# A change to a kernel

A Trainium2 kernel in raw Bass. Each change is traced through the code before it is run; then its result is given, and at the end why.

## The inputs

From the reference program:

~~~python
D_MODEL = 1024
BATCH = 1
SEQ = 512
DEPTH = 2
CHUNK = 64
N_META = 16
Q_BLOCK = 128
N_MIXERS = 3
NEG_INF = -1e30
REL_BUCKETS = 32
REL_MAX_DIST = 128
REL_HEADS = 16
D_FF = 2816
A_HEADS = 8
A_HD = 64
A_VD = 2 * A_HD
B_HEADS = 16
B_Q_RANK = 256
B_KV_RANK = 256
B_VD = 64
IDX_HEADS = 8
IDX_DIM = 64
TOPK_MAX = 256
C_Q_HEADS = 16
C_KV_HEADS = 2
C_GROUP = C_Q_HEADS // C_KV_HEADS
C_HD = 64
WINDOW = 128
WINDOW_CHUNKS = -(-WINDOW // CHUNK)
C_BEHIND = WINDOW_CHUNKS * CHUNK
DEPTH_2 = 1
HEAD_DIM = 64
ATTN_PATTERNS = ((128, 1), (512, 4), (2048, 16))
N_PATTERNS = 3
HEADS_PER_PATTERN = 4
N_ATTN_HEADS = N_PATTERNS * HEADS_PER_PATTERN
ATTN_WIDTH = N_ATTN_HEADS * HEAD_DIM
ATTN_OUT_WIDTH = HEADS_PER_PATTERN * HEAD_DIM
N_KEYS = ATTN_PATTERNS[0][0] // ATTN_PATTERNS[0][1] + 1
REL_MAX_DIST_2 = 2048
SSM_GROUP = 16
SSM_STATE = 64
SSM_WIDTH = 512
SSM_GROUPS = SSM_WIDTH // SSM_GROUP
DT_MIN = 1e-3
DT_MAX = 1e-1
MEM_LEN = 256
XATTN_HEADS = 4
XATTN_HEAD_DIM = 128
def setup_inputs(seed=0):
    out = dict(first_inputs(seed))
    for name, value in second_inputs(seed + 1).items():
        if name != "x":
            out[name + "_2"] = value
    return out
def setup_inputs(seed=0):
    import zlib
    import numpy as np
    out = dict(_drawn_inputs(seed))
    spreads = {}
    factors = {'a_lambda': 3.415,
     'b_q_norm': 8.0,
     'ffn1_norm_2': 8.0,
     'mix_norm_2': 8.0,
     'ssm_a_re_2': 64.0,
     'ssm_a_im_2': 35.472,
     'ssm_log_dt_2': 41.12,
     'ssm_b_re_2': 52.808,
     'ssm_b_im_2': 50.616,
     'ssm_c_re_2': 51.896,
     'ssm_c_im_2': 50.04,
     'mem_norm_2': 8.0,
     'ffn2_norm_2': 24.288,
     'final_norm_2': 7.944,
     'rel_table_2': 3.618}
    for name, (base, spread) in spreads.items():
        noise = np.random.default_rng([zlib.crc32(name.encode()), seed]).standard_normal(out[name].shape)
        drawn = base * np.exp(spread * noise) if base else spread * noise
        out[name] = __import__('jax').numpy.asarray(drawn.astype(out[name].dtype))
    for name, factor in factors.items():
        out[name] = (out[name] * factor).astype(out[name].dtype)
    return out
~~~

## The kernel

This version passes the check below. Parts that the changes do not touch are left out, as marked.

~~~python
import math
from contextlib import ExitStack
import numpy as np
import concourse.bass as bass
from concourse import mybir
F32 = mybir.dt.float32
F32R = mybir.dt.float32r
I32 = mybir.dt.int32
ALU = mybir.AluOpType
ACT = mybir.ActivationFunctionType
AX = mybir.AxisListType
P = 128
D = 1024
KC = D // P
META = 16
SEQ = 512
TOK = META + SEQ
CHUNK = 64
F_FF = 2816
FC = F_FF // P
HEADS = 16
BUCKETS = 32
# ... lines 23 to 38 left out
BIAS_LEN = TOK + P - 1
# ... lines 40 to 43 left out
def folded(ap, n):
    return ap.rearrange("p (a c) -> p a c", a=len(split_tokens(n)))
def build(nc, x_t, meta_t, mem_t, bias_onehot, dil_onehot, rel_bias, dil_table, gains, wi, wo, w_out,
# ... lines 47 to 49 left out
    with top:
        def sb(ctx, name, shape, dt=F32):
            return ctx.enter_context(nc.sbuf_tensor(name, shape, dt))
        retired = []
        def sems(ctx, names):
            got = [ctx.enter_context(nc.semaphore(n)) for n in names.split()]
            with nc.Block() as block:
                @block.gpsimd
                def _(pool):
                    for s in retired:
                        pool.sem_clear(s)
                    for s in got:
                        pool.sem_inc(s, 1)
            retired.clear()
            ctx.callback(retired.extend, got)
            return got
        acc = top.enter_context(nc.psum_tensor("acc", [P, 8, 512], F32))
        h = sb(top, "h", [P, KC, TOK])
        ident = sb(top, "ident", [P, P])
        ones = sb(top, "ones", [P, P])
        ones64 = sb(top, "ones64", [P, P])
        gain = sb(top, "gain", [P, 11, KC])
        eps_t = sb(top, "eps_t", [P, 1])
# ... lines 73 to 77 left out
        bias_there = top.enter_context(nc.semaphore("bias_there"))
        dil_there = top.enter_context(nc.semaphore("dil_there"))
        with ExitStack() as st:
# ... lines 81 to 90 left out
            with nc.Block() as block:
                @block.sync
                def _(sp):
# ... lines 94 to 106 left out
                    sp.dma_start(near_rows, bass.AP(dil_dram.tensor, 0, [[DIL_LEN, SLOTS], [0, P], [1, D0]])
                                 ).then_inc(dil_there, 16)
                    for g in range(2):
                        sp.dma_start(wide_rows[g], bass.AP(dil_dram.tensor, (4 + 4 * g) * DIL_LEN + D0 + g * D1,
                                                           [[DIL_LEN, SLOTS], [0, P], [1, D1]])
                                     ).then_inc(dil_there, 16)
                    sp.wait_ge(moved, 49)
                @block.gpsimd
                def _(pool):
                    pool.memset(ones[:, :], 1.0)
                    pool.memset(eps_t[:, :], EPS)
                    pool.memset(ident[:, :], 0.0).then_inc(zeroed, 1)
                    pool.wait_ge(zeroed, 2)
                    pool.affine_select(out=ident[:, :], in_=ident[:, :], compare_op=ALU.not_equal, fill=1.0,
                                       base=0, pattern=[[-1, P]], channel_multiplier=1)
                @block.vector
                def _(dve):
# ... lines 124 to 128 left out
                    for n, (a, w) in enumerate(cuts_b):
                        dve.wait_ge(vec_mm, 1 + n + 1)
                        dve.tensor_copy(bias_v[:, a:a + w], acc[0:HEADS, n, 0:w]).then_inc(vec_ev, 1)
                    for n, (a, w) in enumerate(cuts_d):
# ... lines 133 to 135 left out
                def _(pe):
                    pe.wait_ge(loaded, 65)
                    pe.wait_ge(filled, 2)
                    for n, (a, w) in enumerate(cuts_b):
                        pe.matmul(acc[0:HEADS, n, 0:w], table[:, :], onehot[:, a:a + w],
                                  start=True, stop=True).then_inc(vec_mm, 1)
                    for n, (a, w) in enumerate(cuts_d):
                        pe.matmul(acc[0:12, len(cuts_b) + n, 0:w], d_table[:, :], d_onehot[:, a:a + w],
                                  start=True, stop=True).then_inc(vec_mm, 1)
        def norm_stage(g, tag, src, at, n, dst=None, hi=None, lo=None, chunks=KC):
            with ExitStack() as st:
                sq = sb(st, tag + "sq", [P, 2, n])
                std = sb(st, tag + "std", [P, n])
                rstd = sb(st, tag + "rstd", [P, n])
                y = sb(st, tag + "y", [P, 2, n]) if dst is None else None
                squared, summed, rooted, normed, rounded, halved = sems(
                    st, " ".join(tag + s for s in ("squared", "summed", "rooted", "normed", "rounded", "halved")))
                pieces = split_tokens(n)
                wide = n // len(pieces)
                with nc.Block() as block:
                    @block.scalar
                    def _(act):
                        for c in range(chunks):
                            if c >= 2:
                                act.wait_ge(summed, 1 + c - 1)
                            act.activation(sq[:, c % 2, :], src[:, c, at:at + n], ACT.Square).then_inc(squared, 1)
                        act.wait_ge(summed, 1 + chunks)
                        act.activation(folded(std[:, :], n), acc[:, 0:len(pieces), 0:wide], ACT.Sqrt,
                                       scale=1.0 / (chunks * P), bias=eps_t[:, :]).then_inc(rooted, 1)
                        if dst is None:
                            for c in range(chunks):
                                act.wait_ge(normed, 1 + c + 1)
                                act.activation(hi[:, c, :], y[:, c % 2, :], ACT.Copy).then_inc(rounded, 1)
                    @block.tensor
                    def _(pe):
                        for c in range(chunks):
                            pe.wait_ge(squared, 1 + c + 1)
                            for b, (a, w) in enumerate(pieces):
                                last = pe.matmul(acc[:, b, 0:w], ones[:, :], sq[:, c % 2, a:a + w],
                                                 start=c == 0, stop=c == chunks - 1)
                            last.then_inc(summed, 1)
                    @block.vector
                    def _(dve):
                        dve.wait_ge(rooted, 2)
                        dve.reciprocal(rstd[:, :], std[:, :])
                        dve.drain()
                        for c in range(chunks):
                            if dst is not None:
                                dve.scalar_tensor_tensor(dst[:, c, :], src[:, c, at:at + n], gain[:, g, c:c + 1],
                                                         rstd[:, :], ALU.mult, ALU.mult)
                                continue
                            if c >= 2:
                                dve.wait_ge(halved, 1 + c - 1)
                            dve.scalar_tensor_tensor(y[:, c % 2, :], src[:, c, at:at + n], gain[:, g, c:c + 1],
                                                     rstd[:, :], ALU.mult, ALU.mult).then_inc(normed, 1)
                            if c >= 1:
                                dve.wait_ge(rounded, 1 + c)
                                dve.tensor_tensor(lo[:, c - 1, :], y[:, (c - 1) % 2, :],
                                                  hi[:, c - 1, :].bitcast(F32), ALU.subtract).then_inc(halved, 1)
                        if dst is None:
                            c = chunks - 1
                            dve.wait_ge(rounded, 1 + chunks)
                            dve.tensor_tensor(lo[:, c, :], y[:, c % 2, :], hi[:, c, :].bitcast(F32),
                                              ALU.subtract).then_inc(halved, 1)
        def ffn_stage(layer, g, tag, at, n):
            pieces = split_tokens(n)
# ... lines 202 to 368 stand in the diff
                w = sb(st, tag + "w", [P, 2, KC * P])
                w0, w1, mm, added = sems(st, " ".join(tag + s for s in "w0 w1 mm added".split()))
                landed = [w0, w1]
                with nc.Block() as block:
                    @block.sync
                    def _(sp):
                        for b in range(2):
                            sp.dma_start(w[:, b, :], w_dram[b]).then_inc(landed[b], 16)
                        with sp.Fori(0, KC // 2 - 1) as i:
                            for b in range(2):
                                sp.wait_ge(mm, 1 + 2 * i + b + 1)
                                sp.dma_start(w[:, b, :], w_dram[bass.ds(2 * i + b + 2, 1)].rearrange(
                                    "a p n -> p (a n)")).then_inc(landed[b], 16)
                    @block.tensor
                    def _(pe):
                        with pe.Fori(0, KC // 2) as i:
                            for b in range(2):
                                pe.wait_ge(landed[b], 1 + 16 * (i + 1))
                                pe.wait_ge(added, 1 + 2 * i + b)
                                for q, (t0, wd) in enumerate(pieces):
                                    for k in range(KC):
                                        last = pe.matmul(acc[:, 2 * b + q, 0:wd], w[:, b, k * P:(k + 1) * P],
                                                         src[:, k, t0:t0 + wd], start=k == 0, stop=k == KC - 1)
                                last.then_inc(mm, 1)
                    @block.vector
                    def _(dve):
                        dve.sem_inc(added, 1)
                        with dve.Fori(0, KC // 2) as i:
                            for b in range(2):
                                dve.wait_ge(mm, 1 + 2 * i + b + 1)
                                for q, (t0, wd) in enumerate(pieces):
                                    hv = h[:, bass.ds(2 * i + b, 1), at + t0:at + t0 + wd].rearrange(
                                        "p o c -> p (o c)")
                                    last = dve.tensor_tensor(hv, acc[:, 2 * b + q, 0:wd], hv, ALU.add)
                                last.then_inc(added, 1)
        def load_bias(block_eng, bw, sem_):
            block_eng.wait_ge(bias_there, 16)
            block_eng.dma_start(bw[:, :, :], bass.AP(bias_rows.tensor, P - 1,
# ... lines 407 to 413 left out
        def diff_stage():
            tiles = [META_TILE] + REAL_TILES
            NT = len(tiles)
            with ExitStack() as st:
                xn = sb(st, "a_xn", [P, KC, TOK])
                norm_stage(1, "a_n_", h, 0, TOK, dst=xn)
# ... lines 420 to 423 left out
        def diff_heads(st, xn, o, tiles, NT):
# ... lines 425 to 427 left out
            sq = sb(st, "a_sq", [P, 2, TOK])
            std = sb(st, "a_std", [P, 2, TOK])
            rstd = sb(st, "a_rstd", [P, 2, TOK])
# ... lines 431 to 446 left out
            (c_in, c_bw, c_dot, c_exp, landed, proj, squared, summed, rooted, qk_ready, v_ready, scored, logits,
             expd, weighed, turned, pt_ready, pv_mm, oh_part, oh_sq, oh_sum, oh_root, o_done) = sems(
# ... lines 449 to 451 left out
            wv = w[:, :].rearrange("p (k c) -> p k c", k=KC)
            pieces = split_tokens(TOK)
            np_ = len(pieces)
            wide = TOK // np_
            flat = acc[:, :, :].rearrange("p b c -> p (b c)")
            BANK = 512
            with nc.Block() as block:
                @block.sync
                def _(sp):
                    sp.dma_start(lam_in[:, :, :], bass.AP(a_lambda.tensor, 0, [[0, P], [64, 4], [1, 64]])
                                 ).then_inc(c_in, 16)
                    sp.dma_start(g_qk[:, :], a_qk_gain).then_inc(c_in, 16)
                    sp.dma_start(g_sub[:, :], a_subln).then_inc(c_in, 16)
                    sp.dma_start(w[:, :], a_qkv[0]).then_inc(landed, 16)
                    load_bias(sp, bw, c_bw)
                    with sp.Fori(1, A_HEADS) as hd:
                        sp.wait_ge(proj, 1 + 3 * hd)
                        sp.dma_start(w[:, :], a_qkv[bass.ds(hd, 1)].rearrange("a p n -> p (a n)")
                                     ).then_inc(landed, 16)
# ... lines 471 to 534 left out
                def _(act):
                    act.wait_ge(c_dot, 2)
                    act.activation(lam_exp[:, :], lam_dot[:, :], ACT.Exp).then_inc(c_exp, 1)
                    def exps(hd, t):
# ... lines 539 to 541 left out
                        for m in range(2):
                            last = act.activation(e[0:P, m, 0:keys], lg[0:P, m, 0:keys], ACT.Exp,
                                                  bias=nmx[0:P, m:m + 1], accum_out=den[0:P, m:m + 1])
                        last.then_inc(expd, 1)
                    with act.Fori(0, A_HEADS) as hd:
# ... lines 547 to 554 left out
                        for s in range(2):
                            act.wait_ge(summed, 1 + 2 * hd + s + 1)
                            act.wait_ge(o_done, 1 + hd)
                            act.activation(folded(std[:, s, :], TOK), acc[:, 6:6 + np_, 0:wide], ACT.Sqrt,
                                           scale=1.0 / 64, bias=eps_t[:, :]).then_inc(rooted, 1)
# ... lines 560 to 576 left out
                        act.activation(folded(std[:, 0, :], TOK), acc[:, 6:6 + np_, 0:wide], ACT.Sqrt,
                                       scale=1.0 / P, bias=eps_t[:, :]).then_inc(oh_root, 1)
# ... lines 579 to 660 left out
        def latents(st, xn, qn, ckv, ckv_t, g_lat, kidx, widx, qidx):
# ... lines 662 to 664 left out
            sq = sb(st, "b_sq", [P, 5, TOK])
            std = sb(st, "b_std", [P, 3, TOK])
            rstd = sb(st, "b_rstd", [P, 3, TOK])
# ... lines 668 to 670 left out
            pieces = split_tokens(TOK)
            np_ = len(pieces)
            wide = TOK // np_
# ... lines 674 to 676 left out
            raw = [(0, 0, SEQ, P), (1, 1, SEQ, P), (2, 2, TOK, P), (3, 4, TOK, P), (None, 6, TOK, 64)]
# ... lines 678 to 681 left out
            with nc.Block() as block:
                @block.sync
                def _(sp):
                    sp.dma_start(g_lat[:, :, :], b_gains).then_inc(landed, 16)
                    sp.dma_start(w[:, :, :], b_in.rearrange("c p n -> p c n")).then_inc(landed, 16)
                    sp.dma_start(w_i[:, :], b_idx).then_inc(landed, 16)
                    sp.dma_start(w_q[:, :], b_qidx).then_inc(landed, 16)
# ... lines 689 to 734 left out
                def _(act):
# ... lines 736 to 741 left out
                    for n, (bank, toks, rows, width) in enumerate(
# ... lines 743 to 745 left out
                        act.activation(folded(std[0:rows, n, 0:toks], toks),
                                       acc[0:rows, bank:bank + len(cut), 0:toks // len(cut)], ACT.Sqrt,
                                       scale=1.0 / width, bias=eps_t[0:rows, :]).then_inc(rooted, 1)
# ... lines 749 to 756 left out
                def _(dve):
# ... lines 758 to 762 left out
                    for n, (toks, rows) in enumerate(((SEQ, P), (TOK, P), (TOK, 64))):
# ... lines 764 to 766 left out
                        if n < 2:
                            to = (qn, ckv)[n]
# ... lines 769 to 796 left out
                def _(act):
                    for n, (i, hd) in enumerate(jobs):
                        keys = META + (i + 1) * P
                        act.wait_ge(scored, 1 + n + 1)
                        if n >= 2:
                            act.wait_ge(added, 1 + n - 1)
                        act.activation(act_r[:, n % 2, 0:keys], flat[:, 1024 * (n % 4):1024 * (n % 4) + keys],
                                       ACT.Relu, scale=64 ** -0.5).then_inc(relued, 1)
# ... lines 805 to 832 left out
        def latent_heads(st, qn, ckv, ckv_t, mb, g_lat, mix):
# ... lines 834 to 836 left out
            sq = sb(st, "l_sq", [P, 2, SEQ])
            std = sb(st, "l_std", [P, SEQ])
            rstd = sb(st, "l_rstd", [P, SEQ])
# ... lines 840 to 851 left out
            landed = [w0, w1]
# ... lines 853 to 856 left out
            with nc.Block() as block:
# ... lines 858 to 872 left out
                def _(pe):
# ... lines 874 to 882 left out
                    with pe.Fori(0, B_HEADS // 2) as i:
                        for u in range(2):
                            hd = 2 * i + u
                            wv = w[:, u, :].rearrange("p (k c) -> p k c", k=2)
# ... lines 887 to 930 left out
                def _(act):
                    def exps(hd, t):
# ... lines 933 to 936 left out
                        act.activation(e[:, t % 2, 0:keys], lg[:, t % 2, 0:keys], ACT.Exp,
                                       bias=nmx[:, t % 2:t % 2 + 1], accum_out=den[:, t % 2:t % 2 + 1]
                                       ).then_inc(expd, 1)
                    with act.Fori(0, B_HEADS // 2) as i:
                        for u in range(2):
# ... lines 942 to 945 left out
                            act.activation(std[:, :], acc[:, 2, :], ACT.Sqrt, scale=1.0 / RANK,
                                           bias=eps_t[:, :]).then_inc(rooted, 1)
# ... lines 948 to 1064 left out
                def _(act):
                    with act.Fori(0, 4) as c:
                        for j in range(4):
                            act.wait_ge(bu_mm, 1 + 4 * c + j + 1)
                            act.wait_ge(scanned, 1 + 4 * c + j)
                            act.activation(xa[:, j % 2, :, PAD:], acc[:, 2 * (j % 2):2 * (j % 2) + 2, :],
                                           ACT.Copy).then_inc(bu_ready, 1)
                    for c in range(4):
                        act.wait_ge(y_pre, 1 + c + 1)
                        act.activation(yg[:, c, :], yg[:, c, :], ACT.Gelu_apprx_tanh)
# ... lines 1075 to 1108 left out
        def scan_operands(st, xn, u, b_t, c_t, pw, d, STEPS):
# ... lines 1110 to 1124 left out
            with nc.Block() as block:
                @block.sync
                def _(sp):
                    sp.dma_start(a[:, :, :], s_a).then_inc(c_in, 16)
                    sp.dma_start(b_in_[:, :, :, :], s_b).then_inc(c_in, 16)
                    sp.dma_start(c_in_[:, :, :, :], s_c).then_inc(c_in, 16)
                    sp.dma_start(d[:, :], s_d).then_inc(c_in, 16)
                    sp.dma_start(w[:, :, :], s_u.rearrange("c p n -> p c n")).then_inc(c_in, 16)
                @block.gpsimd
                def _(pool):
                    pool.memset(groups[:, :], 1.0).then_inc(shape, 1)
                    pool.wait_ge(shape, 2)
                    pool.affine_select(out=groups[:, :], in_=groups[:, :], compare_op=ALU.is_ge, fill=0.0, base=0,
                                       pattern=[[-16, 8]], channel_multiplier=1).then_inc(shape, 1)
                    pool.wait_ge(shape, 3)
                    pool.affine_select(out=groups[:, :], in_=groups[:, :], compare_op=ALU.is_ge, fill=0.0, base=15,
                                       pattern=[[16, 8]], channel_multiplier=-1).then_inc(shape, 1)
# ... lines 1142 to 1181 left out
                def _(dve):
# ... lines 1183 to 1194 left out
                    def rounded(to, x, times):
# ... lines 1196 to 1278 left out
        def dilated_stage(st, xn, at_):
            QKW, NEAR = KC * 384, SEQ + 3
# ... lines 1281 to 1296 left out
            landed = [w0, w1]
            flat = acc[:, :, :].rearrange("p b c -> p (b c)")
            BANK, WIDE = 512, SEQ + 2 * P
            with nc.Block() as block:
# ... lines 1301 to 1316 left out
                def _(pe):
# ... lines 1318 to 1324 left out
                    with pe.Fori(0, SLOTS // 2) as i:
                        for s in range(2):
                            hd = 2 * i + s
                            wq = w[:, s, 0:QKW].rearrange("p (k c) -> p k c", k=KC)
                            wv = w[:, s, QKW:].rearrange("p (k c) -> p k c", k=KC)
# ... lines 1330 to 1435 left out
        def memory_stage(st, xn, xa):
# ... lines 1437 to 1453 left out
                def _(sp):
                    sp.dma_start(mem[:, :, :], mem_t).then_inc(c_mem, 16)
                    sp.wait_ge(c_mem, 17)
            norm_stage(10, "x_n_", mem, 0, MEM, dst=mn)
            with nc.Block() as block:
                @block.sync
                def _(sp):
                    sp.dma_start(w[:, :, :].rearrange("p s n -> p (s n)"), x_qkv[0]).then_inc(landed, 16)
                    with sp.Fori(1, 4) as hd:
                        sp.wait_ge(proj, 1 + 3 * hd)
                        sp.dma_start(w[:, :, :].rearrange("p s n -> p (s n)"),
                                     x_qkv[bass.ds(hd, 1)].rearrange("a p n -> p (a n)")).then_inc(landed, 16)
# ... lines 1466 to 1525 left out
                def _(dve):
# ... lines 1527 to 1532 left out
                    with dve.Fori(0, 4) as hd:
# ... lines 1534 to 1538 left out
                        for t in range(4):
# ... lines 1540 to 1542 left out
                            dve.reciprocal(rden[:, t % 2:t % 2 + 1], den[:, t % 2:t % 2 + 1])
# ... lines 1544 to 1549 left out
        def merge_stage(st, xn, yg, at_, xa, m):
# ... lines 1551 to 1555 left out
            part = sb(st, "g_part", [P, 3, SEQ])
            w0, w1, mm, gated, used, merged = sems(st, "g_w0 g_w1 g_mm g_gated g_used g_merged")
            landed = [w0, w1]
            SIG = (0, 1, 2, 4)
            with nc.Block() as block:
                @block.sync
                def _(sp):
                    for b in range(2):
                        sp.dma_start(w[:, b, :], merge_w[b]).then_inc(landed[b], 16)
                    with sp.Fori(0, KC // 2 - 1) as i:
                        for b in range(2):
                            sp.wait_ge(mm, 1 + NG * (2 * i + b + 1))
                            sp.dma_start(w[:, b, :], merge_w[bass.ds(2 * i + b + 2, 1)].rearrange(
                                "a p n -> p (a n)")).then_inc(landed[b], 16)
                @block.tensor
                def _(pe):
                    with pe.Fori(0, KC // 2) as i:
                        for b in range(2):
                            c = 2 * i + b
                            pe.wait_ge(landed[b], 1 + 16 * (i + 1))
                            at0 = 0
                            for g, (src, n) in enumerate(groups):
# ... lines 1578 to 1584 left out
                                last.then_inc(mm, 1)
                                at0 += n * P
                @block.scalar
                def _(act):
                    with act.Fori(0, KC) as c:
                        act.wait_ge(merged, 1 + c)
                        for n, g in enumerate(SIG):
                            act.wait_ge(mm, 1 + NG * c + g + 1)
                            act.activation(sig[:, n, :], acc[:, g, :], ACT.Sigmoid).then_inc(gated, 1)
                @block.vector
                def _(dve):
                    with dve.Fori(0, KC) as c:
                        for n, (g, s) in enumerate(((3, 3), (5, 1), (6, 2))):
                            dve.wait_ge(mm, 1 + NG * c + g + 1)
                            if n == 0:
                                dve.wait_ge(gated, 1 + 4 * c + 4)
                            dve.tensor_tensor(part[:, n, :], acc[:, g, :], sig[:, s, :], ALU.mult).then_inc(used, 1)
                        dve.drain()
                        dve.tensor_tensor(part[:, 0, :], part[:, 0, :], sig[:, 0, :], ALU.mult)
                        dve.tensor_tensor(part[:, 1, :], part[:, 1, :], part[:, 2, :], ALU.add)
                        dve.drain()
                        dve.tensor_tensor(m[:, bass.ds(c, 1), :].rearrange("p a c -> p (a c)"), part[:, 0, :],
                                          part[:, 1, :], ALU.add).then_inc(merged, 1)
                        dve.drain()
        stages = [
            lambda: ffn_stage(0, 0, "fa_", 0, TOK),
            lambda: diff_stage(),
            lambda: ffn_stage(1, 2, "fb_", 0, TOK),
            lambda: ffn_stage(2, 3, "fc_", 0, TOK),
            lambda: dsa_stage(),
            lambda: ffn_stage(3, 5, "fd_", META, SEQ),
            lambda: ffn_stage(4, 6, "fe_", META, SEQ),
            lambda: mixer_stage(),
            lambda: ffn_stage(5, 8, "ff_", META, SEQ),
        ]
        for n_, s_ in enumerate(stages):
            if first <= n_ < upto:
                s_()
        with ExitStack() as st:
            y = sb(st, "y_out", [P, KC, SEQ])
            if upto == 99:
                norm_stage(9, "fin_", h, META, SEQ, dst=y)
            done, = sems(st, "out_done")
            with nc.Block() as block:
                @block.sync
                def _(sp):
                    sp.dma_start(out, y[:, :, :] if upto == 99 else h[:, :, META:TOK]).then_inc(done, 16)
                    sp.wait_ge(done, 17)
def one_hot(rel, mask, rows):
    out = np.zeros((rows, len(rel)), np.float32)
    for x, (b, m) in enumerate(zip(rel, mask)):
        out[b if m else rows - 1, x] = 1.0
    return out
def two_sided_bucket(rel):
    half, exact, n = BUCKETS // 2, BUCKETS // 4, np.abs(rel)
    large = exact + (np.log(np.maximum(n, 1).astype(np.float32) / exact)
                     / math.log(128 / exact) * (half - exact)).astype(np.int32)
    return np.where(rel > 0, half, 0) + np.where(n < exact, n, np.minimum(large, half - 1))
def causal_bucket(dist):
    exact = BUCKETS // 2
    large = exact + (np.log(np.maximum(dist, 1).astype(np.float32) / exact) / np.log(2048 / exact)
                     * (BUCKETS - exact)).astype(np.int32)
    return np.where(dist < exact, dist, np.minimum(large, BUCKETS - 1)).astype(np.int32)
def bias_constants():
    rel = np.arange(BIAS_LEN) - (TOK - 1)
    bias = one_hot(two_sided_bucket(rel), np.ones(BIAS_LEN, bool), BUCKETS)
    z0 = np.arange(D0) - (SEQ - 1)
    z1 = np.arange(D1) - (P - 1)
    near = (z0 <= 0) & (z0 >= -128)
    mid = z1 <= 0
# ... lines 1655 to 1658 left out
    return bias, dil
def kernel(**inputs):
# ... lines 1661 to 1667 left out
    return _np.ascontiguousarray(y.transpose(1, 0, 2).reshape(D, SEQ).T)[None]
def arrays_of(_np, i):
# ... lines 1670 to 1680 left out
    wi = _np.stack([_np.stack([w.reshape(KC, P, 2, FC, P)[:, :, :, f].transpose(1, 0, 2, 3).reshape(P, -1)
                               for f in range(FC)]) for w in wi_s])
    wo = _np.stack([w.reshape(2, FC // 2, P, KC, P).transpose(3, 0, 2, 1, 4).reshape(2 * KC, P, -1)
# ... lines 1684 to 1689 left out
    a_qkv = tiles(a, [_np.concatenate([span(s * D + hd * P, P) for s in range(3)]) for hd in range(A_HEADS)])
# ... lines 1691 to 1702 left out
    st = lambda v: v.reshape(SC, P).T
# ... lines 1704 to 1747 left out
~~~

## The check

Each version is built for the chip and then run in the instruction-level simulator with its race detector on. The run must end, and the outputs must be finite and agree with the reference within bounds. A version can fail by a data race, a semaphore race, a deadlock, NaN or inf, wrong values, a read of memory that it has not written, or a refusal by the build. The simulator fills memory that was never written with NaN and refuses most reads of bytes that still belong to an earlier tile.

## Change 1, to the kernel above

~~~diff
--- before.py
+++ after.py
@@ -202,167 +202,191 @@
             np_ = len(pieces)
             wide = n // np_
             HF = FC // 2
+            UP, DN = KC * 2 * P, HF * P
             with ExitStack() as st:
                 xh = sb(st, tag + "xh", [P, KC, n], F32R)
                 xl = sb(st, tag + "xl", [P, KC, n], F32R)
-                norm_stage(g, tag + "n_", h, at, n, hi=xh, lo=xl)
                 gh = sb(st, tag + "gh", [P, FC, n], F32R)
                 gl = sb(st, tag + "gl", [P, FC, n], F32R)
-                raw = sb(st, tag + "raw", [P, 2, KC * 2 * P])
-                wh = sb(st, tag + "wh", [P, 2, KC * 2 * P], F32R)
-                wl = sb(st, tag + "wl", [P, 2, KC * 2 * P], F32R)
+                raw = sb(st, tag + "raw", [P, 2, UP])
+                wh = sb(st, tag + "wh", [P, 2, UP], F32R)
+                wl = sb(st, tag + "wl", [P, 2, UP], F32R)
+                sq = sb(st, tag + "sq", [P, 2, n])
+                rstd = sb(st, tag + "rstd", [P, n])
                 silu = sb(st, tag + "silu", [P, n])
                 prod = sb(st, tag + "prod", [P, n])
-                w0, w1, up_hi, up_lo, up_mm, up_silu, up_prod, up_gh, up_gl = sems(
-                    st, " ".join(tag + s for s in "w0 w1 hi lo mm silu_ prod_ gh_ gl_".split()))
-                up_w = [w0, w1]
+                y = (silu, prod)
+                (w0, w1, rounded, split, sq_a, sq_d, summed, rooted, normed, x_hi, x_lo, up_mm, up_silu, up_prod,
+                 g_hi, g_lo, dn_mm, dn_h) = sems(
+                    st, " ".join(tag + s for s in "w0 w1 rounded split sq_a sq_d summed rooted normed x_hi x_lo "
+                                                  "up_mm up_silu up_prod g_hi g_lo dn_mm dn_h".split()))
+                landed = [w0, w1]
                 with nc.Block() as block:
                     @block.sync
                     def _(sp):
                         for b in range(2):
-                            sp.dma_start(raw[:, b, :], wi[layer, b]).then_inc(up_w[b], 16)
+                            sp.dma_start(raw[:, b, :], wi[layer, b]).then_inc(landed[b], 16)
                         with sp.Fori(0, FC // 2 - 1) as i:
                             for b in range(2):
-                                sp.wait_ge(up_lo, 1 + 2 * i + b + 1)
+                                sp.wait_ge(split, 1 + 2 * i + b + 1)
                                 sp.dma_start(raw[:, b, :], wi[layer, bass.ds(2 * i + b + 2, 1)].rearrange(
-                                    "a p n -> p (a n)")).then_inc(up_w[b], 16)
+                                    "a p n -> p (a n)")).then_inc(landed[b], 16)
+                        with sp.Fori(0, KC) as c:
+                            for b in range(2):
+                                sp.wait_ge(split, 1 + FC - 1 + 2 * c + b)
+                                sp.dma_start(raw[:, b, 0:DN], wo[layer, bass.ds(2 * c + b, 1)].rearrange(
+                                    "a p n -> p (a n)")).then_inc(landed[b], 16)
                     @block.tensor
                     def _(pe):
-                        with pe.Fori(0, FC // 2) as i:
+                        for c in range(KC):
+                            pe.wait_ge((sq_a, sq_d)[c % 2], 1 + c // 2 + 1)
+                            for b, (a, w) in enumerate(pieces):
+                                last = pe.matmul(acc[:, b, 0:w], ones[:, :], sq[:, c % 2, a:a + w],
+                                                 start=c == 0, stop=c == KC - 1)
+                            last.then_inc(summed, 1)
+                        def up_group(b, a, first):
+                            wv = wh[:, b, :].rearrange("p (k a c) -> p k a c", k=KC, a=2)
+                            lv = wl[:, b, :].rearrange("p (k a c) -> p k a c", k=KC, a=2)
+                            for k in range(KC):
+                                if first and a == 0:
+                                    pe.wait_ge(x_lo, 1 + k + 1)
+                                for x, part in ((wv, xh), (wv, xl), (lv, xh)):
+                                    for q, (t0, w) in enumerate(pieces):
+                                        last = pe.matmul(acc[:, 4 * b + 2 * a + q, 0:w], x[:, k, a, :],
+                                                         part[:, k, t0:t0 + w],
+                                                         start=k == 0 and part is xh and x is wv,
+                                                         stop=k == KC - 1 and x is lv)
+                            return last
+                        def up_chunk(i, b, first=False):
+                            pe.wait_ge(split, 1 + 2 * i + b + 1)
+                            if first:
+                                pe.wait_ge(rooted, 2)
+                            else:
+                                pe.wait_ge(up_prod, 1 + 2 * i + b)
+                            for a in range(2):
+                                last = up_group(b, a, first)
+                            last.then_inc(up_mm, 1)
+                        up_chunk(0, 0, True)
+                        up_chunk(0, 1)
+                        with pe.Fori(1, FC // 2) as i:
                             for b in range(2):
-                                pe.wait_ge(up_lo, 1 + 2 * i + b + 1)
-                                pe.wait_ge(up_prod, 1 + 2 * i + b)
-                                wv = wh[:, b, :].rearrange("p (k a c) -> p k a c", k=KC, a=2)
-                                lv = wl[:, b, :].rearrange("p (k a c) -> p k a c", k=KC, a=2)
-                                for a in range(2):
-                                    for q, (t0, w) in enumerate(pieces):
-                                        to = acc[:, 4 * b + 2 * a + q, 0:w]
-                                        for k in range(KC):
-                                            pe.matmul(to, wv[:, k, a, :], xh[:, k, t0:t0 + w],
-                                                      start=k == 0, stop=False)
-                                            pe.matmul(to, wv[:, k, a, :], xl[:, k, t0:t0 + w],
-                                                      start=False, stop=False)
-                                            last = pe.matmul(to, lv[:, k, a, :], xh[:, k, t0:t0 + w],
-                                                             start=False, stop=k == KC - 1)
-                                last.then_inc(up_mm, 1)
+                                up_chunk(i, b)
+                        with pe.Fori(0, KC // 2) as i:
+                            for u in range(2):
+                                pe.wait_ge(dn_h, 1 + 2 * i + u)
+                                for b in range(2):
+                                    pe.wait_ge(split, 1 + FC + 4 * i + 2 * u + b + 1)
+                                    if u == 0:
+                                        pe.wait_ge(g_lo, 1 + HF * (b + 1))
+                                    for f in range(HF):
+                                        fs = slice(f * P, f * P + P)
+                                        for x, part in ((wh, gh), (wh, gl), (wl, gh)):
+                                            for q, (t0, w) in enumerate(pieces):
+                                                last = pe.matmul(
+                                                    acc[:, 2 * u + q, 0:w], x[:, b, fs],
+                                                    part[:, b * HF + f, t0:t0 + w],
+                                                    start=b == 0 and f == 0 and x is wh and part is gh,
+                                                    stop=b == 1 and f == HF - 1 and x is wl)
+                                    last.then_inc(dn_mm, 1)
                     @block.scalar
                     def _(act):
-                        def chunk(i, b, more):
+                        def round_weights(b, n_, count):
+                            act.wait_ge(landed[b], 1 + 16 * count)
+                            act.activation(wh[:, b, 0:n_], raw[:, b, 0:n_], ACT.Copy).then_inc(rounded, 1)
+                        for c in range(0, KC, 2):
+                            if c >= 2:
+                                act.wait_ge(summed, 1 + c - 1)
+                            act.activation(sq[:, 0, :], h[:, c, at:at + n], ACT.Square).then_inc(sq_a, 1)
+                        for b in range(2):
+                            round_weights(b, UP, 1)
+                        act.wait_ge(summed, 1 + KC)
+                        act.activation(folded(rstd[:, :], n), acc[:, 0:np_, 0:wide], ACT.Sqrt,
+                                       scale=1.0 / D, bias=eps_t[:, :]).then_inc(rooted, 1)
+                        for c in range(KC):
+                            act.wait_ge(normed, 1 + c + 1)
+                            act.activation(xh[:, c, :], y[c % 2][:, :], ACT.Copy).then_inc(x_hi, 1)
+                        def chunk(i, b, size, count):
                             act.wait_ge(up_mm, 1 + 2 * i + b + 1)
-                            if more:
-                                act.wait_ge(up_w[b], 1 + 16 * (i + 2))
-                                act.activation(wh[:, b, :], raw[:, b, :], ACT.Copy).then_inc(up_hi, 1)
+                            round_weights(b, size, count)
                             act.wait_ge(up_prod, 1 + 2 * i + b + 1)
                             act.activation(folded(silu[:, :], n), acc[:, 4 * b:4 * b + np_, 0:wide],
                                            ACT.Silu).then_inc(up_silu, 1)
                             act.wait_ge(up_prod, 1 + 2 * i + b + 2)
                             act.activation(gh[:, bass.ds(2 * i + b, 1), :].rearrange("p a c -> p (a c)"),
-                                           prod[:, :], ACT.Copy).then_inc(up_gh, 1)
-                        for b in range(2):
-                            act.wait_ge(up_w[b], 17)
-                            act.activation(wh[:, b, :], raw[:, b, :], ACT.Copy).then_inc(up_hi, 1)
+                                           prod[:, :], ACT.Copy).then_inc(g_hi, 1)
+                        act.wait_ge(x_lo, 1 + KC)
                         with act.Fori(0, FC // 2 - 1) as i:
-                            chunk(i, 0, True)
-                            chunk(i, 1, True)
-                        chunk(FC // 2 - 1, 0, False)
-                        chunk(FC // 2 - 1, 1, False)
+                            chunk(i, 0, UP, i + 2)
+                            chunk(i, 1, UP, i + 2)
+                        chunk(FC // 2 - 1, 0, DN, FC // 2 + 1)
+                        chunk(FC // 2 - 1, 1, DN, FC // 2 + 1)
+                        with act.Fori(0, KC - 1) as c:
+                            for b in range(2):
+                                act.wait_ge(dn_mm, 1 + 2 * c + b + 1)
+                                round_weights(b, DN, FC // 2 + 2 + c)
                     @block.vector
                     def _(dve):
-                        def split_weights(b):
-                            dve.tensor_tensor(wl[:, b, :], raw[:, b, :], wh[:, b, :].bitcast(F32),
-                                              ALU.subtract).then_inc(up_lo, 1)
-                        def chunk(i, b, more):
-                            if more:
-                                dve.wait_ge(up_hi, 1 + 2 * i + b + 3)
-                                split_weights(b)
+                        def split_weights(b, n_, count):
+                            dve.wait_ge(rounded, 1 + count + 1)
+                            dve.tensor_tensor(wl[:, b, 0:n_], raw[:, b, 0:n_], wh[:, b, 0:n_].bitcast(F32),
+                                              ALU.subtract).then_inc(split, 1)
+                        def rest_of_x(c):
+                            dve.wait_ge(x_hi, 1 + c + 1)
+                            dve.tensor_tensor(xl[:, c, :], y[c % 2][:, :], xh[:, c, :].bitcast(F32),
+                                              ALU.subtract).then_inc(x_lo, 1)
+                        dve.sem_inc(up_prod, 1)
+                        dve.sem_inc(dn_h, 1)
+                        for c in range(1, KC, 2):
+                            if c >= 3:
+                                dve.wait_ge(summed, 1 + c - 1)
+                            dve.tensor_tensor(sq[:, 1, :], h[:, c, at:at + n], h[:, c, at:at + n],
+                                              ALU.mult).then_inc(sq_d, 1)
+                        split_weights(0, UP, 0)
+                        split_weights(1, UP, 1)
+                        dve.wait_ge(rooted, 2)
+                        dve.reciprocal(rstd[:, :], rstd[:, :])
+                        dve.drain()
+                        for c in range(KC):
+                            if c >= 2:
+                                dve.wait_ge(x_lo, 1 + c - 1)
+                            dve.scalar_tensor_tensor(y[c % 2][:, :], h[:, c, at:at + n], gain[:, g, c:c + 1],
+                                                     rstd[:, :], ALU.mult, ALU.mult).then_inc(normed, 1)
+                            if c >= 1:
+                                rest_of_x(c - 1)
+                        rest_of_x(KC - 1)
+                        def chunk(i, b, size):
+                            split_weights(b, size, 2 * i + b + 2)
                             dve.wait_ge(up_silu, 1 + 2 * i + b + 1)
-                            dve.wait_ge(up_gl, 1 + 2 * i + b)
+                            dve.wait_ge(g_lo, 1 + 2 * i + b)
                             dve.tensor_tensor(folded(prod[:, :], n), folded(silu[:, :], n),
                                               acc[:, 4 * b + 2:4 * b + 2 + np_, 0:wide],
                                               ALU.mult).then_inc(up_prod, 1)
-                            dve.wait_ge(up_gh, 1 + 2 * i + b + 1)
+                            dve.wait_ge(g_hi, 1 + 2 * i + b + 1)
                             gf = bass.ds(2 * i + b, 1)
                             dve.tensor_tensor(gl[:, gf, :].rearrange("p a c -> p (a c)"), prod[:, :],
                                               gh[:, gf, :].rearrange("p a c -> p (a c)").bitcast(F32),
-                                              ALU.subtract).then_inc(up_gl, 1)
-                        dve.sem_inc(up_prod, 1)
-                        for b in range(2):
-                            dve.wait_ge(up_hi, 1 + b + 1)
-                            split_weights(b)
+                                              ALU.subtract).then_inc(g_lo, 1)
+                        dve.wait_ge(x_lo, 1 + KC)
                         with dve.Fori(0, FC // 2 - 1) as i:
-                            chunk(i, 0, True)
-                            chunk(i, 1, True)
-                        chunk(FC // 2 - 1, 0, False)
-                        chunk(FC // 2 - 1, 1, False)
-                w0, w1, dn_hi, dn_lo, dn_mm, dn_h = sems(
-                    st, " ".join(tag + s for s in "dw0 dw1 dhi dlo dmm dh".split()))
-                dn_w = [w0, w1]
-                DN = HF * P
-                with nc.Block() as block:
-                    @block.sync
-                    def _(sp):
-                        for b in range(2):
-                            sp.dma_start(raw[:, b, 0:DN], wo[layer, b]).then_inc(dn_w[b], 16)
-                        with sp.Fori(0, KC - 1) as c:
-                            for b in range(2):
-                                sp.wait_ge(dn_lo, 1 + 2 * c + b + 1)
-                                sp.dma_start(raw[:, b, 0:DN], wo[layer, bass.ds(2 * c + b + 2, 1)].rearrange(
-                                    "a p n -> p (a n)")).then_inc(dn_w[b], 16)
-                    @block.tensor
-                    def _(pe):
-                        with pe.Fori(0, KC // 2) as i:
-                            for u in range(2):
-                                pe.wait_ge(dn_h, 1 + 2 * i + u)
+                            chunk(i, 0, UP)
+                            chunk(i, 1, UP)
+                        chunk(FC // 2 - 1, 0, DN)
+                        chunk(FC // 2 - 1, 1, DN)
+                        def add(c, u, more):
+                            if more:
                                 for b in range(2):
-                                    pe.wait_ge(dn_lo, 1 + 4 * i + 2 * u + b + 1)
-                                    for q, (t0, w) in enumerate(pieces):
-                                        to = acc[:, 2 * u + q, 0:w]
-                                        for f in range(HF):
-                                            fs = slice(f * P, f * P + P)
-                                            pe.matmul(to, wh[:, b, fs], gh[:, b * HF + f, t0:t0 + w],
-                                                      start=b == 0 and f == 0, stop=False)
-                                            pe.matmul(to, wh[:, b, fs], gl[:, b * HF + f, t0:t0 + w],
-                                                      start=False, stop=False)
-                                            last = pe.matmul(to, wl[:, b, fs], gh[:, b * HF + f, t0:t0 + w],
-                                                             start=False, stop=b == 1 and f == HF - 1)
-                                    last.then_inc(dn_mm, 1)
-                    @block.scalar
-                    def _(act):
-                        for b in range(2):
-                            act.wait_ge(dn_w[b], 17)
-                            act.activation(wh[:, b, 0:DN], raw[:, b, 0:DN], ACT.Copy).then_inc(dn_hi, 1)
-                        with act.Fori(0, KC - 1) as c:
-                            for b in range(2):
-                                act.wait_ge(dn_w[b], 1 + 16 * (c + 2))
-                                act.wait_ge(dn_mm, 1 + 2 * c + b + 1)
-                                act.activation(wh[:, b, 0:DN], raw[:, b, 0:DN], ACT.Copy).then_inc(dn_hi, 1)
-                    @block.vector
-                    def _(dve):
-                        def split_weights(b):
-                            dve.tensor_tensor(wl[:, b, 0:DN], raw[:, b, 0:DN], wh[:, b, 0:DN].bitcast(F32),
-                                              ALU.subtract).then_inc(dn_lo, 1)
-                        def add(c, u):
+                                    split_weights(b, DN, FC + 2 * c + b + 2)
                             dve.wait_ge(dn_mm, 1 + 2 * c + 2)
                             for q, (t0, w) in enumerate(pieces):
                                 hv = h[:, bass.ds(c, 1), at + t0:at + t0 + w].rearrange("p o c -> p (o c)")
                                 last = dve.scalar_tensor_tensor(hv, acc[:, 2 * u + q, 0:w], 0.5, hv,
                                                                 ALU.mult, ALU.add)
                             last.then_inc(dn_h, 1)
-                        def chunk(c, u, more):
-                            if more:
-                                for b in range(2):
-                                    dve.wait_ge(dn_hi, 1 + 2 * c + b + 3)
-                                    split_weights(b)
-                            add(c, u)
-                        dve.sem_inc(dn_h, 1)
-                        for b in range(2):
-                            dve.wait_ge(dn_hi, 1 + b + 1)
-                            split_weights(b)
                         with dve.Fori(0, KC // 2 - 1) as i:
-                            chunk(2 * i, 0, True)
-                            chunk(2 * i + 1, 1, True)
-                        chunk(KC - 2, 0, True)
-                        chunk(KC - 1, 1, False)
+                            add(2 * i, 0, True)
+                            add(2 * i + 1, 1, True)
+                        add(KC - 2, 0, True)
+                        add(KC - 1, 1, False)
         def project_stage(w_dram, tag, src, at, n):
             pieces = split_tokens(n)
             with ExitStack() as st:
~~~

### Trace

1. Hunk by hunk.
- Allocations: `norm_stage` is dropped from the FFN. `sq`, `rstd` and `y = (silu, prod)` are added, and `raw`, `wh`, `wl` are shared by both phases.
- Semaphores: one set of 18 replaces the norm, up and down sets.
- sync: `wi` loads, then `wo` loads, on the same `landed[b]`, gated by `split`.
- tensor: norm sums in banks 0 and 1. Up chunks use banks 4b..4b+3, and down columns use banks 2u..2u+1, now in one Block.
- scalar: even squares, rounding of weights, Sqrt, `xh`, chunks, down rounding.
- vector: odd squares, splits, reciprocal, `y`, `xl`, chunks, adds.

2. Space at n=528. `xh`+`xl` take 33792 bytes, `gh`+`gl` 92928, `raw`/`wh`/`wl` 49152, `sq` 4224, and `rstd`, `silu`, `prod` 6336 together, for 186432 in all. The printed persistent tensors add 16896+1536+352+4=18788, giving 205220. The Trainium skill's SBUF page gives about 208 KiB usable, so about 7,600 remain. Lines 73-77 are left out and may hold tensors, so this cannot be finished. Growth over the old peak is 6336.

3. Do the weight loads reuse `raw` safely? In the up loop, i=0,b=0 waits `split`≥2 (chunk 0 split). At i=9,b=1 it waits 21, so 20 splits are done, and it loads chunk 21. The down loop waits `1 + FC - 1 + 2 * c + b`. c=0,b=0 gives 22, so 21 splits are done and chunk 20 has left `raw[0]`. c=1,b=0 gives 24, so DN part 0 is split. c=7,b=1 gives 37 and loads `wo` row 15 of 16. A split follows its rounding, so both readers are covered. Only one DMA per `landed[b]` is in flight at a time.

4. Counts of `landed` and `rounded`. Scalar uses count 1, then i+2 = 2..11, then 12, then 13..19. The DMAs per b number 11+8=19, so these agree. Roundings number 2+20+2+14=38. Vector's counts are 0,1, 2..21, 22,23, then `FC + 2 * c + b + 2` = 24..37. These agree.

5. Norm. Even squares: c=2 waits `summed`≥2 (sum 0), c=6 waits 6 (five sums, 4 included). Odd squares: c=3 waits 3 (sum 1 done), c=7 waits 7. PE's `1 + c // 2 + 1` on each semaphore matches. Could this stall? Scalar rounds weights before waiting `summed`≥9. Vector finishes its squares before its splits, which need those roundings. There is no cycle. Sqrt writes `rstd` and increments `rooted`, vector waits 2, inverts in place, and `dve.drain()` precedes the reads.

6. `y` in `silu`/`prod`. For c=2, vector waits `x_lo`≥2, so `xl` 0 is done, and that followed `x_hi`, scalar's read. Scalar's first Silu follows `x_lo`≥9, so the tiles are free. Every half is written before use. `xh` and `xl` are covered in chunk 0 by `x_lo`≥k+2, and later chunks follow on the same queue.

7. Up PSUM. Chunk 0 overwrites banks 0 and 1 after `rooted`≥2, which is Sqrt's completion. Chunk 1 waits `up_prod`≥2, met by vector's `sem_inc`, and banks 4..7 are unused. Chunk 2 (i=1,b=0) waits 3, so product 0 is done; it followed Silu 0. Chunk 21 (i=10,b=1) waits 22. The base is 1 plus one extra, so 20 products are done, 0..19. Each output has its own bank, and `start` is true once per bank, at `k == 0 and part is xh and x is wv`.

8. `wh`/`wl` turnover. Scalar rounds chunk 2i+b+2 after `up_mm`≥2i+b+2, so PE has finished with that half. `wl` is rewritten after `rounded`. In the down phase, `dn_mm`≥2c+b+2 plays the same part. Operands of the F32R matmuls are written by scalar or vector as F32R tiles, the same forms as in the removed code.

9. Phase boundary. Formerly a Block ended between up and down; now PE runs on. Which readers of banks 0..3 from chunk 20 must finish before down column 0 writes banks 0 and 1? They are scalar's Silu 20 (`acc[:, 4 * b:4 * b + np_, ...]`, b=0, banks 0,1) and, before column 1 writes banks 2 and 3, vector's product (banks 2,3). PE's waits at i=0,u=0,b=0 are:
- `dn_h`≥1, already true.
- `split`≥`1 + FC + 0 + 0 + 1`=24, so 23 splits, the last being DN part 0.
- `g_lo`≥12, so chunks 0..10 are done.

10. Does split 23 follow Silu 20? Scalar's `chunk(10, 0, DN, 12)` waits `up_mm`≥22, calls `round_weights`, and only then issues Silu 20. Vector's `chunk(10, 0, DN)` calls `split_weights` first and only then waits `up_silu`. So split 23 comes from a rounding issued before Silu 20. `g_lo`≥12 is far older. PE's preceding wait, `up_prod`≥22, covers product 19 only. No semaphore reaching PE carries Silu 20's completion. The waits that would, `split`≥25 and `g_lo`≥23, stand at b=1, after the b=0 matmuls with `start` true have already written banks 0 and 1.

11. Does duration hide it? Chunk 21 is 96 matmuls of 264 columns on PE, during which Silu 20 would usually finish. That is timing, not order. The Trainium skill's PSUM page says two engines on one bank and quadrant at once raise a collision, and asks for a semaphore guard by bank. None stands here, so PE's write against scalar's read is unordered.

12. Remaining places. Column 1 (banks 2,3) waits `split`≥26, issued in `add(0, ...)` after product 21, so it is ordered. Column 2 waits `dn_h`≥3, so add 0 is done. Banks 4..7 are not touched by the down phase. `gh`/`gl` chunks 11..21 are read after `g_lo`≥23. In the tail, `add(KC - 1, 1, False)` waits `dn_mm`≥17, all 16 parts. No deadlock was found, and values come out right on the usual timing.

13. Weighing. The counts and arithmetic close. The open fault is down column 0 overwriting banks 0 and 1 with no order after chunk 20's Silu read. It is present in every FFN stage, first in `fa_`. A race detector that follows semaphore order should report it. One that credits later increments already seen could miss it, since the overlap is unlikely in time. The forecast is a data race.

Verdict before the run: it fails with a data race (chance of passing: 30 in 100).

### Result

The version failed with a data race.

~~~text
PsumBankConflict: PSUM bank conflict (core 0): PE WRITE(acc) and the earlier Activation READ(acc) both use PSUM bank 0, partitions 0-31, and nothing orders them: the earlier instruction is Activation instruction #77 and engine PE is only synchronized with Activation instructions through #76.
Prior Instruction I-1058 : ACT Activation wait:S[fa_up_prod]>=22 out=[dt.float32@fa_silu_set:[[528, 128], [1, 528]]] in=[dt.float32@acc_set:[[4096, 128], [512, 2], [1, 264]], 0, 1, 0] func=ActivationFunctionType.Silu  update:S[fa_up_silu]++1
Current Instruction I-694 :  PE Matmult wait:S[fa_g_lo]>=12 out=[dt.float32@acc_set:[[4096, 128], [1, 264]]] in=[dt.float32r@fa_gh_set:[[11616, 128], [1, 264]], dt.float32r@fa_wh_set:[[4096, 128], [1, 128]]] start_tensor_calc=True stop_tensor_calc=False tile_size=(128, 128) tile_position=(0, 0) 
~~~

## Trying a fix

Step 10 found this fault. I-1058, Activation #77, is Silu 20, carrying `up_prod`>=22; #76 is the rounding behind split 23, the last that PE knows. I-694 waits `g_lo`>=12. PE needs product 20, `up_prod`>=`1 + FC`=23, which follows Silu 20 and also frees banks 2 and 3.

~~~diff
--- before.py
+++ after.py
@@ -272,4 +272,5 @@
                             for b in range(2):
                                 up_chunk(i, b)
+                        pe.wait_ge(up_prod, 1 + FC)
                         with pe.Fori(0, KC // 2) as i:
                             for u in range(2):
~~~

The base, vector's `sem_inc` and products 0..20 make 23, so banks 0..3 are free before column 0. Product 20 needs no down matmul, so no cycle arises, and product 21's increment follows it on vector. It uses banks 4..7, which the down phase leaves alone. No space is added. The remaining risk is a second fault in the merged Block that this report hid; the other counts and reuses close on recount. Chance of passing: 85 in 100.

The patched version passed the check.

The patched version passed, so the added wait orders Silu 20 before column 0 and no second fault showed; it was not run on a chip. The patch cures the fault. Column 0 needs only Silu 20, so the wait gives up any overlap with product 20, whose banks 2 and 3 column 1 already guarded through `split`. The try gave product 21 banks 4..7; the product reads banks 6 and 7, and Silu 21 reads banks 4 and 5, none of which the down phase touches. No other printed place needs mending, and the one line serves every `ffn_stage`.

## Why change 1 failed

The deciding rule, stated by the message and by the Trainium skill's PSUM page, is that engines sharing a bank and quadrant must be ordered. A wait on an instruction issued just before the reader does not supply that order. Before the change, the up Block ended before the down Block began, and that boundary protected these lines. A chip raises an error and can corrupt data if the two overlap; whether they would overlap in time here is not run.

The trace in hindsight. The forecast of a data race was right. Steps 9 and 10 decided it and hold: split 23 comes "from a rounding issued before Silu 20". Recounting gives the trace's values: 38 roundings, 96 matmuls in chunk 21.

Step 2 rested on left-out lines 73 to 77. The build got as far as simulation, so space is settled. Step 13's doubt, that a detector crediting increments already seen "could miss it", is settled: this one reported the pair. That the fault stands in every FFN stage follows from the code, but the message shows only `fa_`. The patched version's pass bears out the later column and tail checks in the simulator.

To carry over. When two Blocks that reuse PSUM banks are merged into one, list the last accesses of each bank and quadrant by other engines in the first phase, and check that a wait before the second phase's first write there covers the completion of each, directly or through a later instruction ordered after it, and not only the completion of an instruction issued just before it.
